# A change to a kernel

A Trainium2 kernel in Tile for eight cores. Each change is traced through the code before it is run; then its result is given, and at the end why.

## The inputs

From the reference program:

~~~python
D_MODEL = 1024
BATCH = 1
SEQ = 256
DEPTH = 1
CHUNK = 64
N_META = 16
META_PAD = CHUNK - N_META
DN_HEADS = 4
DN_DK = 128
DN_DV = 128
DN_QK = DN_HEADS * DN_DK
DN_VW = DN_HEADS * DN_DV
SHORT_CONV = 4
CONV_CH = 512
CONV_WIDTH = 31
IN_SIZES = (DN_QK, DN_QK, DN_VW, DN_HEADS, DN_HEADS, DN_VW, 2 * CONV_CH)
IN_COLS = int(sum(IN_SIZES))
IN_SPLITS = [int(i) for i in np.cumsum(IN_SIZES)[:-1]]
N_EXPERTS = 32
TOP_K = 4
D_FF = 1024
SWIGLU_LIMIT = 7.0
SWIGLU_ALPHA = 1.702
MOE_BLOCK = 256
EPS = 1e-6
kernel_name = "hybrid_deltanet_conformer_moe_block"
_drawn_inputs = setup_float32
def setup_float32(seed: int = 0) -> dict:
    key = jax.random.key(0)
    ks = jax.random.split(key, 32)
    f32 = jnp.float32
    nrm = lambda k, shape, scale: jax.random.normal(k, shape, f32) * scale
    gain = lambda k, shape: 1.0 + 0.02 * jax.random.normal(k, shape, f32)
    L = DEPTH
    dt0 = jnp.exp(jax.random.uniform(ks[5], (L, DN_HEADS), f32, np.log(1e-3), np.log(1e-1)))
    return {
        'x': nrm(ks[0], (BATCH, SEQ, D_MODEL), 1.0),
        'meta_tokens': nrm(ks[1], (N_META, D_MODEL), 1.0),
        'norm_mix_g': gain(ks[2], (L, D_MODEL)),
        'w_in': nrm(ks[3], (L, D_MODEL, IN_COLS), D_MODEL ** -0.5),
        'conv_qkv_w': nrm(ks[4], (L, SHORT_CONV, 2 * DN_QK + DN_VW), SHORT_CONV ** -0.5),
        'a_log': jnp.log(jax.random.uniform(ks[6], (L, DN_HEADS), f32, 1.0, 16.0)),
        'dt_bias': dt0 + jnp.log(-jnp.expm1(-dt0)),
        'dn_norm_g': gain(ks[7], (L, DN_DV)),
        'w_dn_out': nrm(ks[8], (L, DN_VW, D_MODEL), DN_VW ** -0.5),
        'b_glu': nrm(ks[9], (L, 2 * CONV_CH), 0.02),
        'conv_dw_w': nrm(ks[10], (L, CONV_WIDTH, CONV_CH), CONV_WIDTH ** -0.5),
        'conv_dw_b': nrm(ks[11], (L, CONV_CH), 0.02),
        'conv_ln_g': gain(ks[12], (L, CONV_CH)),
        'conv_ln_b': nrm(ks[13], (L, CONV_CH), 0.02),
        'w_conv_out': nrm(ks[14], (L, CONV_CH, D_MODEL), CONV_CH ** -0.5),
        'b_conv_out': nrm(ks[15], (L, D_MODEL), 0.02),
        'w_merge': nrm(ks[16], (L, D_MODEL, 2 * D_MODEL), D_MODEL ** -0.5),
        'b_merge': nrm(ks[17], (L, 2 * D_MODEL), 0.02),
        'w_out': nrm(ks[18], (L, D_MODEL, D_MODEL), D_MODEL ** -0.5),
        'norm_ffn_g': gain(ks[19], (L, D_MODEL)),
        'w_router': nrm(ks[20], (L, D_MODEL, N_EXPERTS), D_MODEL ** -0.5),
        'b_router': nrm(ks[21], (L, N_EXPERTS), 0.01),
        'w_gate_up': nrm(ks[22], (L, N_EXPERTS, D_MODEL, 2 * D_FF), D_MODEL ** -0.5),
        'b_gate_up': nrm(ks[23], (L, N_EXPERTS, 2 * D_FF), 0.02),
        'w_down': nrm(ks[24], (L, N_EXPERTS, D_FF, D_MODEL), D_FF ** -0.5),
        'b_down': nrm(ks[25], (L, N_EXPERTS, D_MODEL), 0.02),
        'final_norm_g': gain(ks[26], (D_MODEL,)),
    }
def setup_float32(seed=0):
    import zlib
    import numpy as np
    out = dict(_drawn_inputs(seed))
    spreads = {}
    factors = {'dn_norm_g': 4.301,
     'b_glu': 3.033,
     'conv_ln_g': 2.762,
     'conv_ln_b': 3.141,
     'b_merge': 5.569,
     'b_router': 2.792,
     'b_gate_up': 5.457,
     'b_down': 6.285,
     'final_norm_g': 7.873,
     'b_conv_out': 6.085}
    for name, (base, spread) in spreads.items():
        noise = np.random.default_rng([zlib.crc32(name.encode()), seed]).standard_normal(out[name].shape)
        drawn = base * np.exp(spread * noise) if base else spread * noise
        out[name] = __import__('jax').numpy.asarray(drawn.astype(out[name].dtype))
    for name, factor in factors.items():
        out[name] = (out[name] * factor).astype(out[name].dtype)
    return out
def setup_inputs():
    return {k: jnp.asarray(v).astype(jnp.bfloat16) for k, v in setup_float32(0).items()}
~~~

## The kernel

This version passes the check below. Parts that the changes do not touch are left out, as marked.

~~~python
from concourse import mybir
import concourse.bass as bass
BF = mybir.dt.bfloat16
F16 = mybir.dt.float16
F32 = mybir.dt.float32
U32 = mybir.dt.uint32
A = mybir.ActivationFunctionType
OP = mybir.AluOpType
EX = ("core_a", "core_b", "hbm")
HEAD = ("core_a", "core_b")
GROUPS = [list(range(8))]
NSYNC = mybir.DependencyInfo(mybir.DependencyClass.NoSync, mybir.DependencyReason.DATA)
SYNC = mybir.DependencyInfo(mybir.DependencyClass.Sync, mybir.DependencyReason.DATA)
DEPTH_DMA = 4
CAP = 64
def input_shard_spec():
    return {
        "w_gate_up": (None, EX, None, None),
        "b_gate_up": (None, EX, None),
        "w_down": (None, EX, None, None),
        "b_down": (None, EX, None),
        "w_dn_out": (None, None, EX),
# ... lines 23 to 32 left out
def kernel(tc, ins, outs):
    nc = tc.nc
    V, S, T, PL = nc.vector, nc.scalar, nc.tensor, nc.gpsimd
    PSUM = bass.MemoryType.PSUM
# ... lines 37 to 43 left out
    pp = st.enter_context(tc.tile_pool(name="pp", bufs=1))
    we = st.enter_context(tc.tile_pool(name="we", bufs=1))
    evp = st.enter_context(tc.tile_pool(name="evp", bufs=2))
    ps = st.enter_context(tc.tile_pool(name="ps", bufs=1, space=PSUM))
    cnt = [0]
    def psum(tag="ps", dt=F32, w=None):
        cnt[0] += 1
        w = w or (512 if dt == F32 else 1024)
        return ps.tile([128, w], dt, name=f"ps{cnt[0]}", tag=tag, bufs=4 if tag == "ps" else 2)
    def mk(pool, shape, dt, name, **k):
        return pool.tile(shape, dt, name=name, **k)
    tbl = S.preload_act_table_set("natural_log_exp_and_others")
    p2acts = []
    def act2(*a, **k):
        i = S.activation(*a, **k)
        tc.add_manual_dep(i.ins, tbl.ins.name, NSYNC, reason="table order")
        p2acts.append(i)
        return i
    pm = tc.tile_pool(name="pm", bufs=1)
    pmx = pm.__enter__()
    p1 = tc.tile_pool(name="p1", bufs=1)
    p1x = p1.__enter__()
    p0 = tc.tile_pool(name="p0", bufs=1)
# ... lines 67 to 75 left out
    wm_src = ins["w_merge"][0].rearrange("(k p) f -> p k f", p=128)
    def wslice(name, src, off, n, tile=None, lo=0):
        t = tile if tile is not None else mk(p1x, [128, 8, n], BF, name)
        ld(t[:, :, lo:lo + n], src[:, :, bass.ds(off, n)])
        return t
# ... lines 81 to 126 left out
    ld(xo[16:32], ins["x"][0, bass.ds(pid * 16 + 128, 16), :])
    bgu = mk(pp, [128, 2048], BF, "bgu")
    bdn = mk(pp, [128, 1024], BF, "bdn")
    wdn = mk(pmx, [128, 4, 128], BF, "wdn")
    wcv = mk(pmx, [128, 8, 128], BF, "wcv")
    wout = mk(pmx, [128, 1024], BF, "wout")
    wr = mk(pp, [128, 8, 32], BF, "wr")
    def late_loads():
        ld(wdn[:], ins["w_dn_out"][0].rearrange("(h p) f -> p h f", p=128))
        ld(wcv[64:128], ins["w_conv_out"][0].rearrange("(r p) f -> p r f", p=64))
        ld(wout[:], ins["w_out"][0])
        ld(wr[:], ins["w_router"][0].rearrange("(k p) e -> p k e", p=128))
        for e in range(4):
            ld(bgu[32 * e:32 * e + 1], ins["b_gate_up"][0, e:e + 1, :])
            ld(bdn[32 * e:32 * e + 1], ins["b_down"][0, e:e + 1, :])
    gusrc = [ins["w_gate_up"][0, e].rearrange("(k p) f -> p k f", p=128) for e in range(4)]
    dnsrc = [ins["w_down"][0, e].rearrange("(k p) f -> p k f", p=128) for e in range(4)]
    stream = []
    WG, WD = {}, {}
    def wload(tile_ap, src):
        d = nc.sync.dma_start(tile_ap, src)
        if len(stream) >= DEPTH_DMA:
            tc.add_manual_dep(d.ins, stream[-DEPTH_DMA].ins.name, SYNC, reason="pace")
        stream.append(d)
    def load_gu(e, pool, slot):
        WG[e] = []
        for k in range(8):
            t = pool.tile([128, 2048], BF, name=f"wg{e}_{k}", tag=f"wg{slot}_{k}")
            for h in range(2):
                wload(t[:, 1024 * h:1024 * h + 1024], gusrc[e][:, k, 1024 * h:1024 * h + 1024])
            WG[e].append(t)
    def load_dn(e, pool, slot):
        kt = []
        for k in range(4):
            t = pool.tile([128, 2, 1024], BF, name=f"wd{e}_{k}", tag=f"wd{slot}_{k}")
            if e < 3:
                for h in range(2):
                    wload(t[:, h], dnsrc[e][:, 2 * k + h])
            kt.append(t)
        if e == 3:
            for h in range(2):
                for k in range(4):
                    wload(kt[k][:, :, 512 * h:512 * h + 512], dnsrc[e][:, 2 * k:2 * k + 2, 512 * h:512 * h + 512])
        WD[e] = lambda k, h: kt[k // 2][:, k % 2, 512 * h:512 * h + 512]
    load_gu(0, we, 0)
    load_dn(0, we, 0)
    late_loads()
    load_gu(1, we, 1)
    identf = mk(pp, [128, 128], F32, "identf")
    PL.memset(identf[:], 0.0)
    PL.affine_select(out=identf[:], in_=identf[:], compare_op=OP.not_equal, fill=1.0, base=0,
                     pattern=[[-1, 128]], channel_multiplier=1)
    ident = mk(pp, [128, 128], BF, "ident")
    V.tensor_copy(ident[:], identf[:])
    identh = mk(pp, [128, 128], F16, "identh")
    V.tensor_copy(identh[:], identf[:])
    onesb = mk(pp, [128, 128], BF, "onesb")
    V.memset(onesb[:], 1.0)
    onesf = mk(pp, [128, 128], F32, "onesf")
    V.memset(onesf[:], 1.0)
# ... lines 187 to 191 left out
    V.memset(cst[:, 2:3], 1.0)
    def col(r, lo=0, hi=128):
        return vec[lo:hi, r:r + 1]
    warm = psum("fil")
    for i in range(70):
        T.matmul(warm[:, 0:128], lhsT=onesb[:], rhs=onesb[:], start=True, stop=True)
    ss = mk(pp, [128, 4], F32, "ss")
    V.memset(ss[:], 1.0)
# ... lines 200 to 206 left out
    rs = mk(pp, [128, 4], F32, "rs")
    def rsqrt_cols(dst, src, pool_exp, scale, eps):
        V.tensor_scalar(dst, src, scale, eps, op0=OP.mult, op1=OP.add)
        PL.tensor_tensor(dst, dst, pool_exp, op=OP.pow)
# ... lines 211 to 226 left out
    for k in range(8):
# ... lines 228 to 233 left out
        else:
            V.tensor_scalar(hnT[:, k, 16:272], p[:, 0:256], col(R_G1 + k), None, op0=OP.mult)
    def mask(name, pool, pattern_sign, strict, dt=F16):
        m = mk(pool, [128, 128], dt, name)
        PL.memset(m[:], 1.0)
        PL.affine_select(out=m[:], in_=m[:], compare_op=OP.is_gt if strict else OP.is_ge, fill=0.0, base=0,
                         pattern=[[pattern_sign, 128]], channel_multiplier=-pattern_sign)
        return m
# ... lines 242 to 247 left out
    def blockmask(name, s, off):
        m = mk(pmx, [128, 128], F16, name)
        n = 128 // s
        if off == 0:
# ... lines 252 to 254 left out
            PL.affine_select(out=v, in_=v, compare_op=OP.is_ge, fill=0.0, base=s - 1,
                             pattern=[[s, n], [0, s]], channel_multiplier=-1)
        else:
            v = m[:].rearrange("p (b w c) -> p b w c", w=2, c=s)
            n2 = n // 2
            PL.memset(m[:], 0.0)
            PL.affine_select(out=v[:, :, 0], in_=nonesh[:].rearrange("p (b w c) -> p b w c", w=2, c=s)[:, :, 0],
                             compare_op=OP.is_ge, fill=0.0, base=-s, pattern=[[-2 * s, n2], [0, s]],
                             channel_multiplier=1)
            PL.affine_select(out=v[:, :, 0], in_=v[:, :, 0], compare_op=OP.is_ge, fill=0.0, base=2 * s - 1,
                             pattern=[[2 * s, n2], [0, s]], channel_multiplier=-1)
        return m
    bd16 = blockmask("bd16", 16, 0)
    mUb = mk(pmx, [128, 128], F16, "mUb")
# ... lines 269 to 281 left out
    def wide(name, m):
        w_ = mk(pmx, [128, 272], F16, name)
        PL.tensor_copy(w_[:, 0:16], m[:, 112:128])
        PL.tensor_copy(w_[:, 16:272].rearrange("p (c f) -> p c f", c=2), m[:].unsqueeze(1).to_broadcast([128, 2, 128]))
        return w_
    wLs, wUb, wbd = wide("wLs", mLs), wide("wUb", mUb), wide("wbd", bd16)
    wid = wide("wid", identh)
    id2 = mk(pmx, [128, 64], BF, "id2")
    for h in range(2):
        PL.tensor_copy(id2[64 * h:64 * h + 64], ident[64 * h:64 * h + 64, 64 * h:64 * h + 64])
    dw = mk(pmx, [128, 16, 64], BF, "dw")
    iota = mk(pp, [128, 128], F32, "iota")
    PL.iota(iota[:], [[1, 128]], base=-1000, channel_multiplier=0, allow_small_or_imprecise_dtypes=True)
    p0.__exit__(None, None, None)
    p2 = tc.tile_pool(name="p2", bufs=1, reuse_waits="tile")
    p2x = p2.__enter__()
    msched = tc.manual_schedule(engines={mybir.EngineType.PE, mybir.EngineType.DVE, mybir.EngineType.Activation})
    msched.__enter__()
    def proj_part(p, w, k0, k1, ntok):
        for k in range(k0, k1):
            T.matmul(p[:, 0:ntok], lhsT=w(k), rhs=hnT[:, k, 272 - ntok:272], start=(k == 0), stop=(k == 7))
    def proj(w, ntok=272, tag="acc"):
        p = psum(tag)
        proj_part(p, w, 0, 8, ntok)
        return p
    def sigmoid(dst, x):
        act2(dst, x, A.Exp, scale=-1.0)
        act2(dst, dst, A.Ln, bias=1.0)
        act2(dst, dst, A.Exp, scale=-1.0)
    def cols(w, lo=0):
        return lambda k: w[:, k, lo:lo + 128]
    CS = (slice(112, 128), slice(128, 256), slice(256, 384))
    LS = (slice(0, 128), slice(128, 256), slice(256, 384))
    W = slice(112, 384)
    C3, C2 = (0, 1, 2), (1, 2)
    def conv4_pre(n, r):
        xin = mk(p1x, [128, 275], F16, f"xin{n}")
        V.memset(xin[:, 0:3], 0.0)
        d = mk(p1x, [128, 4, 128], BF, f"d{n}")
        for j in range(4):
            V.tensor_scalar(d[:, j], ident[:], col(r + j), None, op0=OP.mult)
        return xin, d
    def conv4_mm(xin, d, tag):
        c = psum(tag)
        for j in range(4):
            T.matmul(c[:, 0:272], lhsT=d[:, j], rhs=xin[:, j:j + 272], start=(j == 0), stop=(j == 3))
        return c
    def v3(t):
        return t[:].rearrange("p (c f) -> p c f", c=3)
    def bc3(m, n=3):
        return m[:].unsqueeze(1).to_broadcast([128, n, 128])
    def mm3(lhs, rhs, chunks=C3, tag="ps"):
        p = psum(tag)
        for c in chunks:
            T.matmul(p[:, CS[c]], lhsT=lhs[:, LS[c]], rhs=rhs[:, CS[c]], start=True, stop=True)
        return p
    def accum(first, second, c):
        p = psum()
        for i in c:
            for n_, (l, r_) in enumerate((first, second)):
                T.matmul(p[:, CS[i]], lhsT=l[:] if l is identh else l[:, LS[i]],
                         rhs=r_[:] if r_ is identh else r_[:, CS[i]], start=(n_ == 0), stop=(n_ == 1))
        return p
    def f16(name, tag):
        return mk(p2x, [128, 384], F16, name, tag=tag)
    B = {}
    def gen():
# ... lines 349 to 385 left out
        cps = psum("fil")
        def taps(lo, hi):
            for j in range(lo, hi):
                T.matmul(cps[64:128, 0:256], lhsT=dw[:, j], rhs=uin[:, 16 + 2 * j:272 + 2 * j],
                         start=(j == 0), stop=(j == 15))
# ... lines 391 to 423 left out
        with tc.collective(replica_groups=GROUPS, shared_outs=[every0[:]], sems=1, stream="c0") as cc:
            inc = cc.remote_dma_broadcast_einops(every0[:], mine0[:], remote_sem=cc.sems[0],
                                                 repeat="R p f -> S p R f")
            cc.wait_inc(cc.sems[0], inc, acquire=[every0[:]])
        S.copy(xinq[:, 3:275], pq[:, 0:272])
        vs = mk(p1x, [128, 272], F16, "vs")
# ... lines 430 to 483 left out
        QKT = mk(p2x, [128, 384], F16, "QKT")
# ... lines 485 to 526 left out
        every2 = evp.tile([128, 8, 256], F16, name="every2", tag="ev")
        B["every2"] = every2
        with tc.collective(replica_groups=GROUPS, shared_outs=[every2[64:128]], sems=1, stream="c2") as cc:
            inc = cc.remote_dma_broadcast_einops(every2[64:128], mine2[64:128], remote_sem=cc.sems[0],
                                                 repeat="R p f -> S p R f")
            cc.wait_inc(cc.sems[0], inc, acquire=[every2[64:128]])
        xTo = mk(pp, [128, 8, 32], BF, "xTo")
        B["xTo"] = xTo
# ... lines 535 to 539 left out
    def tok_mm(src, chunks):
        p = psum("fil", dt=F16)
        for c in chunks:
            cs = slice(128 * c, 128 * c + 128)
            T.transpose(p[:, cs], src[:, cs], identh[:])
        return p
    def tok_copy(p, n, name):
        t = mk(p2x, [128, 384], F16, name)
        S.copy(t[:, 0:128 * n], p[:, 0:128 * n])
        return t
    def warm(n, tag="fil"):
        w_ = psum(tag)
        for _ in range(n):
            T.matmul(w_[:, 0:128], lhsT=onesb[:], rhs=onesb[:], start=True, stop=True)
    pieces = gen()
    def fill(n=1):
        for _ in range(n):
            next(pieces, None)
# ... lines 558 to 637 left out
    X = pads["Xa"]
    V.tensor_tensor(X[:, W], wid[:], D[:, W], op=OP.subtract)
    N = []
# ... lines 641 to 669 left out
    Y = f16("Y3", "Ya")
    S.copy(Y[:, 128:384], pY[:, 128:384])
    X = X3
    fill(1)
    for i in range(3):
# ... lines 675 to 681 left out
        if i < 2:
# ... lines 683 to 685 left out
            Y = Yn
        X = Xn
        fill(1)
    def Xc(c):
        t = X3 if c == 0 else X
        return t[:, 128 * c:128 * c + 128]
# ... lines 692 to 753 left out
    with tc.collective(replica_groups=GROUPS, shared_outs=[every1[:]], sems=1, stream="c1") as cc:
        inc = cc.remote_dma_broadcast_einops(every1[:], mine1[:], remote_sem=cc.sems[0], repeat="R p f -> S p R f")
        cc.wait_inc(cc.sems[0], inc, acquire=[every1[:]])
    for _ in pieces:
        pass
# ... lines 759 to 786 left out
    every3 = evp.tile([128, 8, 256], F16, name="every3", tag="ev")
    with tc.collective(replica_groups=GROUPS, shared_outs=[every3[:]], sems=1, stream="c3") as cc:
        inc = cc.remote_dma_broadcast_einops(every3[:], mine3[:].rearrange("p s b c -> p s (b c)"),
                                             remote_sem=cc.sems[0], rearrange="R p S f -> S p R f")
        cc.wait_inc(cc.sems[0], inc, acquire=[every3[:]])
    p2.__exit__(None, None, None)
    p1.__exit__(None, None, None)
    pm.__exit__(None, None, None)
    pc = st.enter_context(tc.tile_pool(name="pc", bufs=1, reuse_waits="tile"))
# ... lines 796 to 815 left out
    for k in range(8):
        T.matmul(prt[0:32, 0:1], lhsT=hsq[:, 32 * k:32 * k + 32], rhs=onesb[:, 0:1], start=(k == 0), stop=(k == 7))
    rs2 = mk(pp, [32, 1], F32, "rs2")
    rsqrt_cols(rs2[:], prt[0:32, 0:1], neghalf[0:32, 0:1], 1.0 / 1024, 1e-6)
    plg = psum()
    for k in range(8):
        T.matmul(plg[0:32, 0:32], lhsT=hg[:, k], rhs=wrf[:, k], start=(k == 0), stop=(k == 7))
    pht = psum(dt=BF)
    for k in range(8):
        T.transpose(pht[0:32, 128 * k:128 * k + 128], hgb[:, k], ident[:])
    mine4 = mk(pc, [32, 1056], BF, "mine4", tag="mine4")
    lg = mk(pp, [32, 32], F32, "lg")
    V.scalar_tensor_tensor(lg[:], plg[0:32, 0:32], rs2[:], brt[:], op0=OP.mult, op1=OP.add)
    m8 = mk(pp, [32, 8], F32, "m8")
    V.max(m8[:], lg[:])
# ... lines 831 to 837 left out
    V.tensor_tensor(rest[:], rest[:], lg[:], op=OP.not_equal)
    S.activation(mine4[:, 0:512], pht[0:32, 0:512], A.Copy, scale=rs2[:])
    V.tensor_scalar(mine4[:, 512:1024], pht[0:32, 512:1024], rs2[:], None, op0=OP.mult)
    es = mk(pp, [32, 1], F32, "es")
    V.scalar_tensor_tensor(e32[:], e32[:], 1.0, rest[:], op0=OP.mult, op1=OP.mult, accum_out=es[:])
    V.reciprocal(es[:], es[:])
    V.tensor_scalar(mine4[:, 1024:1056], e32[:], es[:], None, op0=OP.mult)
    every4 = mk(pc, [128, 2, 1056], BF, "every4", tag="every4")
    with tc.collective(replica_groups=GROUPS, shared_outs=[every4[:]], sems=1, stream="c4") as cc:
        inc = cc.remote_dma_broadcast_einops(every4[:], mine4[:], remote_sem=cc.sems[0],
                                             repeat="R (t p) f -> S (R p) t f", sizes={"t": 2})
        cc.wait_inc(cc.sems[0], inc, acquire=[every4[:]])
    tbl3 = S.preload_act_table_set("silu_and_others")
    for a in p2acts:
        tc.add_manual_dep(tbl3.ins, a.ins.name, NSYNC, reason="table order")
    warm(50)
    gate = mk(pp, [128, 2, 4], F32, "gate")
    V.tensor_copy(gate[:], every4[:, :, bass.ds(pid * 4 + 1024, 4)])
    msk = mk(pp, [128, 2, 4], BF, "msk")
    V.tensor_scalar(msk[:], gate[:], 0.0, None, op0=OP.is_gt)
    ppos = psum("acc")
    T.matmul(ppos[:, 0:4], lhsT=tri[:], rhs=msk[:, 0], start=True, stop=True)
    T.matmul(ppos[:, 4:8], lhsT=tri[:], rhs=msk[:, 1], start=True, stop=False)
    T.matmul(ppos[:, 4:8], lhsT=onesb[:], rhs=msk[:, 0], start=False, stop=True)
    for t in range(2):
        T.matmul(ppos[:, 8:12], lhsT=onesb[:], rhs=msk[:, t], start=(t == 0), stop=(t == 1))
    warm(24, "ps")
    pm_ = mk(pp, [128, 2, 4], F32, "pm_")
    V.scalar_tensor_tensor(pm_[:].rearrange("p t e -> p (t e)"), msk[:].rearrange("p t e -> p (t e)"), -1000.0,
                           ppos[:, 0:8], op0=OP.mult, op1=OP.add)
    sel = mk(pc, [128, 2, 3, 64], BF, "sel")
    for t in range(2):
        V.tensor_tensor(sel[:, t], iota[:, 0:64].unsqueeze(1).to_broadcast([128, 3, 64]),
                        pm_[:, t, 0:3].unsqueeze(2).to_broadcast([128, 3, 64]), op=OP.is_equal)
    cnt_i = mk(pp, [128, 4], U32, "cnt_i")
    V.tensor_copy(cnt_i[:], ppos[:, 8:12])
    cv = [nc.values_load(cnt_i[0:1, e:e + 1], min_val=0, max_val=256) for e in range(4)]
    sel3 = mk(pc, [128, 2, 128], BF, "sel3")
    sg3 = mk(pc, [128, 2, 128], BF, "sg3")
    selg = mk(pc, [128, 2, 3, 2, 64], BF, "selg")
    for t in range(2):
        V.tensor_scalar(sel3[:, t], iota[:], pm_[:, t, 3:4], None, op0=OP.is_equal)
        for d in range(2):
            PL.tensor_tensor(selg[:, t, :, d], sel[:, t], gate[:, t, 0:3].unsqueeze(2).to_broadcast([128, 3, 64]),
                             op=OP.mult)
        PL.tensor_scalar(sg3[:, t], sel3[:, t], gate[:, t, 3:4], 0.0, op0=OP.mult, op1=OP.add)
    wk2 = st.enter_context(tc.tile_pool(name="wk2", bufs=2))
    po5 = []
    ATL = (mybir.EngineType.PE, mybir.EngineType.Activation, mybir.EngineType.DVE, mybir.EngineType.Pool,
           mybir.EngineType.SP)
    class Job:
        def __init__(self, e, xT, gT):
            self.e, self.xT, self.gT = e, xT, gT
    def gather(b, lo, n, dst, src, tag, eng):
        p = psum(tag)
        m = 4 if n == 128 else 2 if n > 64 else 8
        for i in range(m):
            for t in range(2):
                T.matmul(p[:, n * i:n * i + n], lhsT=every4[:, t, (m * b + i) * 128:(m * b + i + 1) * 128],
                         rhs=src(t), start=(t == 0), stop=(t == 1))
        eng(dst[:, m * b:m * b + m, lo:lo + n], p[:, 0:m * n].rearrange("p (b c) -> p b c", b=m))
    def gate_up(j):
        e = j.e
        j.pg = (psum(), psum())
        for q, p in enumerate(j.pg):
            for h in range(2):
                T.matmul(p[64 * h:64 * h + 64, :], lhsT=onesb[32 * e:32 * e + 1, 0:64],
                         rhs=bgu[32 * e:32 * e + 1, 1024 * q + 512 * h:1024 * q + 512 * h + 512],
                         start=True, stop=False, tile_position=(32 * e, 64 * h))
        for k in range(8):
            for q, p in enumerate(j.pg):
                for h in range(2):
                    T.matmul(p[64 * h:64 * h + 64, :], lhsT=j.xT(k),
                             rhs=WG[e][k][:, 1024 * q + 512 * h:1024 * q + 512 * h + 512],
                             start=False, stop=(k == 7))
    def swiglu(pg, pu_, dst):
        g1 = wk2.tile([128, 512], BF, name="g1", bufs=1)
        V.tensor_scalar(g1[:], pg[:], 7.0, None, op0=OP.min)
        S.activation(dst, g1[:], A.Silu, scale=1.702)
        uc_ = wk2.tile([128, 512], BF, name="uc_", bufs=1)
        V.tensor_scalar(uc_[:], pu_[:], -7.0, 7.0, op0=OP.max, op1=OP.min)
        V.scalar_tensor_tensor(dst, uc_[:], 1.0, dst, op0=OP.add, op1=OP.mult)
    def act_(j):
        j.ac = wk2.tile([128, 512], BF, name="sl", tag="sl")
        swiglu(j.pg[0], j.pg[1], j.ac[:])
    def trans(j):
        pt = psum(dt=BF)
        for b in range(4):
            T.transpose(pt[:, 128 * b:128 * b + 128], j.ac[:, 128 * b:128 * b + 128], ident[:])
        j.aT = wk2.tile([128, 512], BF, name="aT", tag="aT")
        S.activation(j.aT[:], pt[:, 0:512], A.Copy, scale=1.0 / 1.702)
    def down(j):
        e = j.e
        py = psum()
        for h in range(2):
            T.matmul(py[64 * h:64 * h + 64, :], lhsT=onesb[32 * e:32 * e + 1, 0:64],
                     rhs=bdn[32 * e:32 * e + 1, 512 * h:512 * h + 512], start=True, stop=False,
                     tile_position=(32 * e, 64 * h))
        for kk in range(8):
            lo = (kk % 4) * 128 + (kk // 4) * 64
            for h in range(2):
                T.matmul(py[64 * h:64 * h + 64, :], lhsT=j.aT[:, lo:lo + 64], rhs=WD[e](kk, h),
                         start=False, stop=(kk == 7))
        j.yE = wk2.tile([128, 512], BF, name="yE", tag="yE")
        S.copy(j.yE[:], py[:])
    def combine(j, first=False):
        for i in range(4):
            for h in range(2):
                b = i + 4 * h
                T.matmul(po5[b // 2][:, 256 * (b % 2):256 * (b % 2) + 256],
                         lhsT=j.yE[64 * h:64 * h + 64, 128 * i:128 * i + 128], rhs=j.gT(h),
                         start=(first and b % 2 == 0), stop=False, skip_group_check=True)
    def gate_t(dst, src, tag, n=2):
        p = psum(tag, dt=BF)
        for t in range(2):
            T.transpose(p[:, 128 * t:128 * t + 128], src(t), ident[:])
        S.copy(dst.rearrange("p (s t q) -> p t s q", t=2, s=8),
               p[:, 0:256].rearrange("p (t s q) -> p t s q", t=2, s=8))
    sox = mk(pc, [128, 2, 64], BF, "sox")
    sgx = mk(pc, [128, 2, 2, 64], BF, "sgx")
    gx = mk(pc, [128, 256], BF, "gx")
    xx = mk(pc, [128, 8, 64], BF, "xx")
    base = mk(pc, [128, 1], F32, "base")
    def more(e, first):
        with tc.If(cv[e] > first):
            V.memset(base[:], float(first))
            with tc.For_i(first, cv[e], 64):
                for t in range(2):
                    V.tensor_scalar(sox[:, t], iota[:, 0:64], base[:], pm_[:, t, e:e + 1], op0=OP.add, op1=OP.is_equal)
                    V.tensor_scalar(sgx[:, t], sox[:, t].unsqueeze(1).to_broadcast([128, 2, 64]),
                                    gate[:, t, e:e + 1], None, op0=OP.mult)
                gather(0, 0, 64, xx, lambda t: sox[:, t], "ps", V.tensor_copy)
                gate_t(gx[:], lambda t: sgx[:, t].rearrange("p a s -> p (a s)"), "ps")
                j = Job(e, lambda k: xx[:, k], lambda h: gx[64 * h:64 * h + 64])
                gate_up(j)
                act_(j)
                trans(j)
                down(j)
                combine(j)
                V.tensor_scalar(base[:], base[:], 64.0, None, op0=OP.add)
    xe = mk(pc, [128, 8, 192], BF, "xe")
    GT = mk(pc, [128, 3, 256], BF, "GT")
    J = [Job(e, lambda k, e=e: xe[:, k, 64 * e:64 * e + 64], lambda h, e=e: GT[64 * h:64 * h + 64, e])
         for e in range(3)]
    for b in range(4):
        gather(b, 0, 192, xe, lambda t: sel[:, t].rearrange("p e s -> p (e s)"), ("acc", "ps")[b % 2],
               V.tensor_copy if b % 2 else S.copy)
    gate_up(J[0])
    act_(J[0])
    for e in range(3):
        gate_t(GT[:, e], lambda t: selg[:, t, e].rearrange("p a s -> p (a s)"), "acc" if e % 2 else "fil")
    x3 = mk(pc, [128, 8, 128], BF, "x3")
    for b in range(2):
        gather(b, 0, 128, x3, lambda t: sel3[:, t], ("acc", "fil")[b], (S.copy, V.tensor_copy)[b])
    GT3 = mk(pc, [128, 256], BF, "GT3")
    gate_t(GT3[:], lambda t: sg3[:, t], "fil")
    trans(J[0])
    gate_up(J[1])
    act_(J[1])
    down(J[0])
    po5.extend([psum("acc"), psum("acc"), psum("fil"), psum("fil")])
    trans(J[1])
    combine(J[0], True)
    more(0, 64)
    load_gu(3, we, 0)
    load_dn(3, we, 0)
    gate_up(J[2])
    act_(J[2])
    down(J[1])
    trans(J[2])
    combine(J[1])
    more(1, 64)
    down(J[2])
    combine(J[2])
    more(2, 64)
    more(3, 128)
    pg3 = [psum() for _ in range(4)]
    for f in range(4):
        T.matmul(pg3[f][:], lhsT=onesb[96:97, :], rhs=bgu[96:97, 512 * f:512 * f + 512], start=True, stop=False,
                 tile_position=(96, 0))
    for k in range(8):
        for f in range(4):
            T.matmul(pg3[f][:], lhsT=x3[:, k], rhs=WG[3][k][:, 512 * f:512 * f + 512], start=False, stop=(k == 7))
    aT3 = []
    for f in range(2):
        a3 = wk2.tile([128, 512], BF, name="a3", tag="sl")
        swiglu(pg3[f], pg3[2 + f], a3[:])
        pt = psum(dt=BF)
        for b in range(4):
            T.transpose(pt[:, 128 * b:128 * b + 128], a3[:, 128 * b:128 * b + 128], ident[:])
        t3 = wk2.tile([128, 512], BF, name="t3", tag="aT")
        S.activation(t3[:], pt[:, 0:512], A.Copy, scale=1.0 / 1.702)
        aT3 += [t3[:, 128 * b:128 * b + 128] for b in range(4)]
    every5 = []
    for h in range(2):
        py = psum()
        T.matmul(py[:], lhsT=onesb[96:97, :], rhs=bdn[96:97, 512 * h:512 * h + 512], start=True, stop=False,
                 tile_position=(96, 0))
        for k in range(8):
            T.matmul(py[:], lhsT=aT3[k], rhs=WD[3](k, h), start=False, stop=(k == 7))
        y3 = wk2.tile([128, 512], BF, name="y3", tag="yE")
        for i in range(2):
            (S.copy, V.tensor_copy)[i](y3[:, 256 * i:256 * i + 256], py[:, 256 * i:256 * i + 256])
        mine5 = mk(pc, [128, 8, 4, 32], BF, f"mine5{h}")
        for i in range(2):
            for b in range(4 * h + 2 * i, 4 * h + 2 * i + 2):
                T.matmul(po5[b // 2][:, 256 * (b % 2):256 * (b % 2) + 256], lhsT=y3[:, 128 * (b - 4 * h):128 * (b - 4 * h) + 128],
                         rhs=GT3[:], start=False, stop=True, skip_group_check=True)
            (S.copy, V.tensor_copy)[i](mine5[:, :, 2 * i:2 * i + 2].rearrange("p s b c -> p b s c"),
                                       po5[2 * h + i][:].rearrange("p (b s c) -> p b s c", b=2, s=8))
        ev5 = evp.tile([128, 8, 128], BF, name=f"every5{h}", tag="ev")
        every5.append(ev5)
        with tc.collective(replica_groups=GROUPS, shared_outs=[ev5[:]], sems=1, stream=f"c5{h}") as cc:
            inc = cc.remote_dma_broadcast_einops(ev5[:], mine5[:].rearrange("p s b c -> p s (b c)"),
                                                 remote_sem=cc.sems[0], rearrange="R p S f -> S p R f")
            cc.wait_inc(cc.sems[0], inc, acquire=[ev5[:]])
    warm(40, "ps")
    pf = psum()
    for h in range(2):
        for r in range(8):
            T.matmul(pf[:, 128 * h:128 * h + 128], lhsT=ident[:], rhs=every5[h][:, r], start=(r == 0), stop=(r == 7))
    oT = mk(pp, [128, 8, 32], F32, "oT")
    V.tensor_tensor(oT[:], pf[:, 0:256].rearrange("p (k c) -> p k c", k=8), hT[:], op=OP.add)
    fsq = mk(pp, [128, 256], BF, "fsq")
    S.activation(fsq[:], oT[:].rearrange("p k c -> p (k c)"), A.Square)
    og = mk(pp, [128, 8, 32], BF, "og")
    V.tensor_tensor(og[:], oT[:], vec[:, R_GF:R_GF + 8].unsqueeze(2).to_broadcast([128, 8, 32]), op=OP.mult)
    pfs = psum()
    for k in range(8):
        T.matmul(pfs[0:32, 0:1], lhsT=fsq[:, 32 * k:32 * k + 32], rhs=onesb[:, 0:1], start=(k == 0), stop=(k == 7))
    rs6 = mk(pp, [32, 1], F32, "rs6")
    rsqrt_cols(rs6[:], pfs[0:32, 0:1], neghalf[0:32, 0:1], 1.0 / 1024, 1e-6)
    pft = psum(dt=BF)
    for k in range(8):
        T.transpose(pft[0:32, 128 * k:128 * k + 128], og[:, k], ident[:])
    mine6 = [mk(pc, [32, 512], BF, f"mine6{h}") for h in range(2)]
    S.activation(mine6[0][:], pft[0:32, 0:512], A.Copy, scale=rs6[:])
    V.tensor_scalar(mine6[1][:], pft[0:32, 512:1024], rs6[:], None, op0=OP.mult)
    msched.__exit__(None, None, None)
    osrc = outs[0][0].rearrange("(t p) d -> p t d", p=128)
    for h in range(2):
        every6 = mk(pc, [128, 2, 512], BF, f"every6{h}", tag=f"every6{h}")
        with tc.collective(replica_groups=GROUPS, shared_outs=[every6[:]], sems=1, stream=f"c6{h}") as cc:
            inc = cc.remote_dma_broadcast_einops(every6[:], mine6[h][:], remote_sem=cc.sems[0],
                                                 repeat="R (t p) f -> S (R p) t f", sizes={"t": 2})
            cc.wait_inc(cc.sems[0], inc, acquire=[every6[:]])
        (nc.sync, nc.scalar)[h].dma_start(osrc[:, :, 512 * h:512 * h + 512], every6[:])
    st.close()
~~~

## The check

Each version is built for the chip and then run in the instruction-level simulator with its race detector on. The run must end, and the outputs must be finite and agree with the reference within bounds. A version can fail by a data race, a semaphore race, a deadlock, NaN or inf, wrong values, a read of memory that it has not written, or a refusal by the build. The simulator fills memory that was never written with NaN and refuses most reads of bytes that still belong to an earlier tile. Tile gives a tile its slot at its first write; tiles of one tag take their slots in the order in which the code first writes them, while other ready work may be reordered; a deadlock over slots is found when the kernel is built.

## Change 1, to the kernel above

~~~diff
--- before.py
+++ after.py
@@ -159,14 +159,9 @@
         kt = []
         for k in range(4):
             t = pool.tile([128, 2, 1024], BF, name=f"wd{e}_{k}", tag=f"wd{slot}_{k}")
-            if e < 3:
-                for h in range(2):
-                    wload(t[:, h], dnsrc[e][:, 2 * k + h])
+            for h in range(2):
+                wload(t[:, h], dnsrc[e][:, 2 * k + h])
             kt.append(t)
-        if e == 3:
-            for h in range(2):
-                for k in range(4):
-                    wload(kt[k][:, :, 512 * h:512 * h + 512], dnsrc[e][:, 2 * k:2 * k + 2, 512 * h:512 * h + 512])
         WD[e] = lambda k, h: kt[k // 2][:, k % 2, 512 * h:512 * h + 512]
     load_gu(0, we, 0)
     load_dn(0, we, 0)
@@ -290,8 +285,8 @@
     for h in range(2):
         PL.tensor_copy(id2[64 * h:64 * h + 64], ident[64 * h:64 * h + 64, 64 * h:64 * h + 64])
     dw = mk(pmx, [128, 16, 64], BF, "dw")
-    iota = mk(pp, [128, 128], F32, "iota")
-    PL.iota(iota[:], [[1, 128]], base=-1000, channel_multiplier=0, allow_small_or_imprecise_dtypes=True)
+    iota = mk(pp, [128, 64], F32, "iota")
+    PL.iota(iota[:], [[1, 64]], base=-1000, channel_multiplier=0, allow_small_or_imprecise_dtypes=True)
     p0.__exit__(None, None, None)
     p2 = tc.tile_pool(name="p2", bufs=1, reuse_waits="tile")
     p2x = p2.__enter__()
@@ -850,6 +845,8 @@
     tbl3 = S.preload_act_table_set("silu_and_others")
     for a in p2acts:
         tc.add_manual_dep(tbl3.ins, a.ins.name, NSYNC, reason="table order")
+    xx = mk(pc, [128, 8, 64], BF, "xx")
+    PL.memset(xx[:], 0.0)
     warm(50)
     gate = mk(pp, [128, 2, 4], F32, "gate")
     V.tensor_copy(gate[:], every4[:, :, bass.ds(pid * 4 + 1024, 4)])
@@ -865,26 +862,23 @@
     pm_ = mk(pp, [128, 2, 4], F32, "pm_")
     V.scalar_tensor_tensor(pm_[:].rearrange("p t e -> p (t e)"), msk[:].rearrange("p t e -> p (t e)"), -1000.0,
                            ppos[:, 0:8], op0=OP.mult, op1=OP.add)
-    sel = mk(pc, [128, 2, 3, 64], BF, "sel")
+    sel = mk(pc, [128, 2, 4, 64], BF, "sel")
     for t in range(2):
-        V.tensor_tensor(sel[:, t], iota[:, 0:64].unsqueeze(1).to_broadcast([128, 3, 64]),
-                        pm_[:, t, 0:3].unsqueeze(2).to_broadcast([128, 3, 64]), op=OP.is_equal)
+        V.tensor_tensor(sel[:, t], iota[:].unsqueeze(1).to_broadcast([128, 4, 64]),
+                        pm_[:, t].unsqueeze(2).to_broadcast([128, 4, 64]), op=OP.is_equal)
     cnt_i = mk(pp, [128, 4], U32, "cnt_i")
     V.tensor_copy(cnt_i[:], ppos[:, 8:12])
     cv = [nc.values_load(cnt_i[0:1, e:e + 1], min_val=0, max_val=256) for e in range(4)]
-    sel3 = mk(pc, [128, 2, 128], BF, "sel3")
-    sg3 = mk(pc, [128, 2, 128], BF, "sg3")
-    selg = mk(pc, [128, 2, 3, 2, 64], BF, "selg")
-    for t in range(2):
-        V.tensor_scalar(sel3[:, t], iota[:], pm_[:, t, 3:4], None, op0=OP.is_equal)
-        for d in range(2):
-            PL.tensor_tensor(selg[:, t, :, d], sel[:, t], gate[:, t, 0:3].unsqueeze(2).to_broadcast([128, 3, 64]),
-                             op=OP.mult)
-        PL.tensor_scalar(sg3[:, t], sel3[:, t], gate[:, t, 3:4], 0.0, op0=OP.mult, op1=OP.add)
+    po5 = [psum("acc"), psum("acc"), psum("fil"), psum("fil")]
+    for p in po5:
+        T.matmul(p[:], lhsT=onesb[:], rhs=xx[:].rearrange("p a b -> p (a b)"), start=True, stop=False,
+                 skip_group_check=True)
+    selg = mk(pc, [128, 2, 4, 2, 64], BF, "selg")
+    for d in range(2):
+        PL.tensor_tensor(selg[:, :, :, d].rearrange("p t e s -> p (t e) s"),
+                         sel[:].rearrange("p t e s -> p (t e) s"),
+                         gate[:].rearrange("p t e -> p (t e)").unsqueeze(2).to_broadcast([128, 8, 64]), op=OP.mult)
     wk2 = st.enter_context(tc.tile_pool(name="wk2", bufs=2))
-    po5 = []
-    ATL = (mybir.EngineType.PE, mybir.EngineType.Activation, mybir.EngineType.DVE, mybir.EngineType.Pool,
-           mybir.EngineType.SP)
     class Job:
         def __init__(self, e, xT, gT):
             self.e, self.xT, self.gT = e, xT, gT
@@ -917,16 +911,16 @@
         uc_ = wk2.tile([128, 512], BF, name="uc_", bufs=1)
         V.tensor_scalar(uc_[:], pu_[:], -7.0, 7.0, op0=OP.max, op1=OP.min)
         V.scalar_tensor_tensor(dst, uc_[:], 1.0, dst, op0=OP.add, op1=OP.mult)
-    def act_(j):
-        j.ac = wk2.tile([128, 512], BF, name="sl", tag="sl")
+    def act_(j, ac=None):
+        j.ac = ac or wk2.tile([128, 512], BF, name="sl", tag="sl")
         swiglu(j.pg[0], j.pg[1], j.ac[:])
-    def trans(j):
+    def trans(j, aT=None):
         pt = psum(dt=BF)
         for b in range(4):
             T.transpose(pt[:, 128 * b:128 * b + 128], j.ac[:, 128 * b:128 * b + 128], ident[:])
-        j.aT = wk2.tile([128, 512], BF, name="aT", tag="aT")
+        j.aT = aT or wk2.tile([128, 512], BF, name="aT", tag="aT")
         S.activation(j.aT[:], pt[:, 0:512], A.Copy, scale=1.0 / 1.702)
-    def down(j):
+    def down(j, yE=None):
         e = j.e
         py = psum()
         for h in range(2):
@@ -938,15 +932,15 @@
             for h in range(2):
                 T.matmul(py[64 * h:64 * h + 64, :], lhsT=j.aT[:, lo:lo + 64], rhs=WD[e](kk, h),
                          start=False, stop=(kk == 7))
-        j.yE = wk2.tile([128, 512], BF, name="yE", tag="yE")
+        j.yE = yE or wk2.tile([128, 512], BF, name="yE", tag="yE")
         S.copy(j.yE[:], py[:])
-    def combine(j, first=False):
+    def combine(j):
         for i in range(4):
             for h in range(2):
                 b = i + 4 * h
                 T.matmul(po5[b // 2][:, 256 * (b % 2):256 * (b % 2) + 256],
                          lhsT=j.yE[64 * h:64 * h + 64, 128 * i:128 * i + 128], rhs=j.gT(h),
-                         start=(first and b % 2 == 0), stop=False, skip_group_check=True)
+                         start=False, stop=False, skip_group_check=True)
     def gate_t(dst, src, tag, n=2):
         p = psum(tag, dt=BF)
         for t in range(2):
@@ -956,106 +950,109 @@
     sox = mk(pc, [128, 2, 64], BF, "sox")
     sgx = mk(pc, [128, 2, 2, 64], BF, "sgx")
     gx = mk(pc, [128, 256], BF, "gx")
-    xx = mk(pc, [128, 8, 64], BF, "xx")
     base = mk(pc, [128, 1], F32, "base")
-    def more(e, first):
-        with tc.If(cv[e] > first):
-            V.memset(base[:], float(first))
-            with tc.For_i(first, cv[e], 64):
-                for t in range(2):
-                    V.tensor_scalar(sox[:, t], iota[:, 0:64], base[:], pm_[:, t, e:e + 1], op0=OP.add, op1=OP.is_equal)
-                    V.tensor_scalar(sgx[:, t], sox[:, t].unsqueeze(1).to_broadcast([128, 2, 64]),
-                                    gate[:, t, e:e + 1], None, op0=OP.mult)
-                gather(0, 0, 64, xx, lambda t: sox[:, t], "ps", V.tensor_copy)
-                gate_t(gx[:], lambda t: sgx[:, t].rearrange("p a s -> p (a s)"), "ps")
-                j = Job(e, lambda k: xx[:, k], lambda h: gx[64 * h:64 * h + 64])
-                gate_up(j)
-                act_(j)
-                trans(j)
-                down(j)
-                combine(j)
+    acx = mk(pc, [128, 512], BF, "acx")
+    aTx = mk(pc, [128, 512], BF, "aTx")
+    def more_in(e, first):
+        for t in range(2):
+            V.tensor_scalar(sox[:, t], iota[:], first, pm_[:, t, e:e + 1], op0=OP.add, op1=OP.is_equal)
+        gather(0, 0, 64, xx, lambda t: sox[:, t], "ps", V.tensor_copy)
+        for t in range(2):
+            V.tensor_scalar(sgx[:, t], sox[:, t].unsqueeze(1).to_broadcast([128, 2, 64]), gate[:, t, e:e + 1], None,
+                            op0=OP.mult)
+        gate_t(gx[:], lambda t: sgx[:, t].rearrange("p a s -> p (a s)"), "ps")
+        j = Job(e, lambda k: xx[:, k], lambda h: gx[64 * h:64 * h + 64])
+        gate_up(j)
+        act_(j, acx)
+        return j
+    def more_out(j):
+        trans(j, aTx)
+        down(j, acx)
+        combine(j)
+        with tc.If(cv[j.e] > 128):
+            V.memset(base[:], 128.0)
+            with tc.For_i(128, cv[j.e], 64):
+                i = more_in(j.e, base[:])
+                trans(i, aTx)
+                down(i, acx)
+                combine(i)
                 V.tensor_scalar(base[:], base[:], 64.0, None, op0=OP.add)
-    xe = mk(pc, [128, 8, 192], BF, "xe")
-    GT = mk(pc, [128, 3, 256], BF, "GT")
+    def more(e):
+        with tc.If(cv[e] > 64):
+            more_out(more_in(e, 64.0))
+    xe = mk(pc, [128, 8, 256], BF, "xe")
+    GT = mk(pc, [128, 4, 256], BF, "GT")
     J = [Job(e, lambda k, e=e: xe[:, k, 64 * e:64 * e + 64], lambda h, e=e: GT[64 * h:64 * h + 64, e])
-         for e in range(3)]
+         for e in range(4)]
     for b in range(4):
-        gather(b, 0, 192, xe, lambda t: sel[:, t].rearrange("p e s -> p (e s)"), ("acc", "ps")[b % 2],
+        gather(b, 0, 256, xe, lambda t: sel[:, t].rearrange("p e s -> p (e s)"), "ps",
                V.tensor_copy if b % 2 else S.copy)
+    more(0)
     gate_up(J[0])
     act_(J[0])
-    for e in range(3):
-        gate_t(GT[:, e], lambda t: selg[:, t, e].rearrange("p a s -> p (a s)"), "acc" if e % 2 else "fil")
-    x3 = mk(pc, [128, 8, 128], BF, "x3")
-    for b in range(2):
-        gather(b, 0, 128, x3, lambda t: sel3[:, t], ("acc", "fil")[b], (S.copy, V.tensor_copy)[b])
-    GT3 = mk(pc, [128, 256], BF, "GT3")
-    gate_t(GT3[:], lambda t: sg3[:, t], "fil")
+    for e in range(4):
+        gate_t(GT[:, e], lambda t: selg[:, t, e].rearrange("p a s -> p (a s)"), "ps")
     trans(J[0])
+    more(1)
     gate_up(J[1])
     act_(J[1])
+    load_gu(3, we, 0)
     down(J[0])
-    po5.extend([psum("acc"), psum("acc"), psum("fil"), psum("fil")])
+    load_dn(3, we, 0)
     trans(J[1])
-    combine(J[0], True)
-    more(0, 64)
-    load_gu(3, we, 0)
-    load_dn(3, we, 0)
+    combine(J[0])
+    more(2)
     gate_up(J[2])
     act_(J[2])
     down(J[1])
     trans(J[2])
     combine(J[1])
-    more(1, 64)
+    with tc.If(cv[3] > 64):
+        j3 = more_in(3, 64.0)
+    gate_up(J[3])
+    act_(J[3])
     down(J[2])
+    trans(J[3])
     combine(J[2])
-    more(2, 64)
-    more(3, 128)
-    pg3 = [psum() for _ in range(4)]
-    for f in range(4):
-        T.matmul(pg3[f][:], lhsT=onesb[96:97, :], rhs=bgu[96:97, 512 * f:512 * f + 512], start=True, stop=False,
-                 tile_position=(96, 0))
-    for k in range(8):
-        for f in range(4):
-            T.matmul(pg3[f][:], lhsT=x3[:, k], rhs=WG[3][k][:, 512 * f:512 * f + 512], start=False, stop=(k == 7))
-    aT3 = []
-    for f in range(2):
-        a3 = wk2.tile([128, 512], BF, name="a3", tag="sl")
-        swiglu(pg3[f], pg3[2 + f], a3[:])
-        pt = psum(dt=BF)
-        for b in range(4):
-            T.transpose(pt[:, 128 * b:128 * b + 128], a3[:, 128 * b:128 * b + 128], ident[:])
-        t3 = wk2.tile([128, 512], BF, name="t3", tag="aT")
-        S.activation(t3[:], pt[:, 0:512], A.Copy, scale=1.0 / 1.702)
-        aT3 += [t3[:, 128 * b:128 * b + 128] for b in range(4)]
+    with tc.If(cv[3] > 64):
+        more_out(j3)
     every5 = []
+    py = psum()
     for h in range(2):
-        py = psum()
-        T.matmul(py[:], lhsT=onesb[96:97, :], rhs=bdn[96:97, 512 * h:512 * h + 512], start=True, stop=False,
-                 tile_position=(96, 0))
-        for k in range(8):
-            T.matmul(py[:], lhsT=aT3[k], rhs=WD[3](k, h), start=False, stop=(k == 7))
-        y3 = wk2.tile([128, 512], BF, name="y3", tag="yE")
-        for i in range(2):
-            (S.copy, V.tensor_copy)[i](y3[:, 256 * i:256 * i + 256], py[:, 256 * i:256 * i + 256])
-        mine5 = mk(pc, [128, 8, 4, 32], BF, f"mine5{h}")
-        for i in range(2):
-            for b in range(4 * h + 2 * i, 4 * h + 2 * i + 2):
-                T.matmul(po5[b // 2][:, 256 * (b % 2):256 * (b % 2) + 256], lhsT=y3[:, 128 * (b - 4 * h):128 * (b - 4 * h) + 128],
-                         rhs=GT3[:], start=False, stop=True, skip_group_check=True)
-            (S.copy, V.tensor_copy)[i](mine5[:, :, 2 * i:2 * i + 2].rearrange("p s b c -> p b s c"),
-                                       po5[2 * h + i][:].rearrange("p (b s c) -> p b s c", b=2, s=8))
-        ev5 = evp.tile([128, 8, 128], BF, name=f"every5{h}", tag="ev")
+        T.matmul(py[64 * h:64 * h + 64, :], lhsT=onesb[96:97, 0:64], rhs=bdn[96:97, 512 * h:512 * h + 512],
+                 start=True, stop=False, tile_position=(96, 64 * h))
+    j = J[3]
+    for kk in range(8):
+        lo = (kk % 4) * 128 + (kk // 4) * 64
+        for h in range(2):
+            T.matmul(py[64 * h:64 * h + 64, :], lhsT=j.aT[:, lo:lo + 64], rhs=WD[3](kk, h), start=False,
+                     stop=(kk == 7))
+    y3 = wk2.tile([128, 512], BF, name="y3", tag="yE")
+    for i in range(2):
+        (S.copy, V.tensor_copy)[i](y3[:, 256 * i:256 * i + 256], py[:, 256 * i:256 * i + 256])
+    mine5 = [mk(pc, [128, 8, 4, 32], BF, f"mine5{i}") for i in range(2)]
+    for i in range(2):
+        for h in range(2):
+            b0 = 4 * h + 2 * i
+            for b in (b0, b0 + 1):
+                T.matmul(po5[b // 2][:, 256 * (b % 2):256 * (b % 2) + 256],
+                         lhsT=y3[64 * h:64 * h + 64, 128 * (b % 4):128 * (b % 4) + 128], rhs=j.gT(h),
+                         start=False, stop=True, skip_group_check=True)
+            (S.copy, V.tensor_copy)[h](mine5[i][:, :, 2 * h:2 * h + 2].rearrange("p s b c -> p b s c"),
+                                       po5[b0 // 2][:].rearrange("p (b s c) -> p b s c", b=2, s=8))
+        ev5 = evp.tile([128, 8, 128], BF, name=f"every5{i}", tag="ev")
         every5.append(ev5)
-        with tc.collective(replica_groups=GROUPS, shared_outs=[ev5[:]], sems=1, stream=f"c5{h}") as cc:
-            inc = cc.remote_dma_broadcast_einops(ev5[:], mine5[:].rearrange("p s b c -> p s (b c)"),
+        with tc.collective(replica_groups=GROUPS, shared_outs=[ev5[:]], sems=1, stream=f"c5{i}") as cc:
+            inc = cc.remote_dma_broadcast_einops(ev5[:], mine5[i][:].rearrange("p s b c -> p s (b c)"),
                                                  remote_sem=cc.sems[0], rearrange="R p S f -> S p R f")
             cc.wait_inc(cc.sems[0], inc, acquire=[ev5[:]])
     warm(40, "ps")
     pf = psum()
-    for h in range(2):
+    pf4 = pf[:, 0:256].rearrange("p (h i c) -> p i h c", h=2, i=2)
+    for i in range(2):
         for r in range(8):
-            T.matmul(pf[:, 128 * h:128 * h + 128], lhsT=ident[:], rhs=every5[h][:, r], start=(r == 0), stop=(r == 7))
+            T.matmul(pf4[:, i], lhsT=ident[:], rhs=every5[i][:, r].rearrange("p (h c) -> p h c", h=2),
+                     start=(r == 0), stop=(r == 7))
     oT = mk(pp, [128, 8, 32], F32, "oT")
     V.tensor_tensor(oT[:], pf[:, 0:256].rearrange("p (k c) -> p k c", k=8), hT[:], op=OP.add)
     fsq = mk(pp, [128, 256], BF, "fsq")
~~~

### Trace

1. Hunks in order.
 - `load_dn`: expert 3 now loads `wd0_k` per `(k, h)` like the others.
 - `iota`: 128 to 64 columns.
 - `xx` moved up, `PL.memset(xx[:], 0.0)` added.
 - `sel` gains expert 3; `sel3`, `sg3`, `x3`, `GT3`, `ATL` go; `po5` (2 `acc`, 2 `fil` banks) is allocated early and written with a zero matmul; `selg` is [128,2,4,2,64].
 - `act_`, `trans`, `down` take optional tiles; `combine` never starts a group.
 - `more` splits into `more_in`/`more_out` with `acx`, `aTx`; the loop begins at 128.
 - Main order: `more(e)` before each job, expert 3 as a 64-slot job, its overflow split over two `If` blocks.
 - Tail: one `py` with column halves, `mine5` split by `i`, `pf` written through `pf4`.

2. Do the new DMAs cover `WD[3]`? For k=0, h=0,1 they write `t[:, 0]` and `t[:, 1]` from rows 0 and 1; k=3 writes rows 6 and 7. The reader takes `kt[k // 2][:, k % 2, 512*h...]`, so kk=7 reads `kt[3][:,1]`. All bytes are written.

3. Does 64-column `iota` still select correctly? It holds -1000..-937. `pm_` is position-1000 for chosen tokens and position (at least 0) otherwise. `sel` catches 0..63. With 64.0 added, the range is -936..-873, positions 64..127; base 128 gives 128..191; base 192 gives 192..255, ending at -745. An unchosen token never matches. The `tri` definition is left out, but its use is unchanged. One immediate and one fp32 pointer scalar, or two fp32 pointers in the loop, respect the Trainium skill's rule (VectorE page) that two pointer scalars share a dtype. Every later printed use of `iota` fits in 64 columns.

4. Is `xx` written before the zero matmuls read it? The memset covers [128,8,64] and `rhs=xx[:].rearrange("p a b -> p (a b)")` is 512 columns under the same tile name, so Tile orders Pool before PE. Later `V.tensor_copy` into `xx` inside an `If` is a write after that read on the same tile, also tracked. `onesb` is finite, so the products are 0.

5. Can the four early `po5` banks starve anything? Banks: `ps` 4, `acc` 2, `fil` 2, total 8. The second `acc` request may need the bank of `ppos`; its readers, `pm_` and `V.tensor_copy(cnt_i...)`, precede in DVE order, and they depend on no `po5` matmul. `warm(50)` used `fil` and has no later reader. After that line, `gather`, `gate_t`, `gate_up`, `trans`, `down`, `warm(40, "ps")`, `pf`, `pfs`, `pft` all name `ps` or default to it. No later tile asks for `acc` or `fil`. That closes the slot question for those tags.

6. Does accumulation with `start=False` everywhere work? The zero matmul has start=True over 128 partitions and 512 columns, so it clears and sets every bit and writes 0. Per the Trainium skill's PSUM page, a following matmul without the first flag adds where the bit is set. Nothing later starts in those four banks. If an `If` is skipped, the bits are unaffected.
 Row tiles: `yE[64*h...]` goes to bank `b//2` with b=i+4h: h=0 reaches only `po5[0..1]`, h=1 only `po5[2..3]`. The skill's row-tile collision between h=0 and h=1 therefore does not arise. The final matmuls use `y3[64*h...]` with b in 4h+2i.., the same split. The full-array zeroing is separated from the first `combine` by four gathers whose copies go through other engines, and by `gate_up`, `act_` and `trans`, on which `combine` depends through `yE`.

7. Shapes of the widened gather: n=256 gives m=2; p columns 0..255 and 256..511, exactly a bank. b=0 fills `xe` rows 0,1, b=3 rows 6,7. Group i=1 starts after i=0 has finished both t. `J[3]` reads `xe[:, k, 192:256]`. Correct.

8. `selg[:, :, :, d]`: strides t=512, e=128, s=1, so `(t e)` merges at stride 128, count 8. `sel` merges at 64, `gate` at 1. SBUF operands only, so GpSimd is legal. `gate_t` reads `selg[:, t, e]` as 128 columns, both copies d=0,1 written. `GT` rows 0..63 and 64..127 duplicate the slots, as `gT(h)` wants.

9. Are `acx` and `aTx` overwritten too soon? In `more_in`, `swiglu` writes `acx`; `trans` reads it into PSUM; `down(j, acx)` writes `yE` there only after matmuls on `aTx`, which depend on those transposes. `combine` reads `acx` and `gx`. The nested loop then rewrites `sox`, `xx`, `gx`, `acx` after those reads; Tile tracks the named tiles. `ac or wk2.tile(...)` rests on a tile object being true; no printed line suggests otherwise.

10. Expert 3's split: the first `If(cv[3] > 64)` leaves `acx` and `gx` live; between the blocks only `gate_up(J[3])`, `act_`, `down(J[2])`, `trans(J[3])`, `combine(J[2])` run, and these use `wk2`, `xe`, `GT`. `xx` and `sox` are no longer needed. The second `If` tests the same register, so a read occurs only where the write occurred. The PSUM pair `j.pg` is consumed by `act_` in the first block, so no `ps` bank is carried across.

11. Weights: are slot 0 tiles replaced while still wanted? `more(0)` now precedes `gate_up(J[0])`, and `load_gu(3, we, 0)` comes after both; `load_dn(3, we, 0)` follows `down(J[0])`. All readers of `WG[0]`, `WD[0]` are earlier in the text. SP waits there for PE work that depends on nothing later on SP. `WG[3]` exists before `more_in(3, ...)`. `load_gu(2)`, `load_dn(1)` and `load_dn(2)` are in left-out lines.

12. `wk2` rotation, two buffers: `aT` for J[2] waits on `down(J[0])`, earlier; J[3] waits on `down(J[1])`, earlier. `yE`: `down(J[2])` reuses J[0]'s, after `combine(J[0])`; `y3` reuses J[1]'s, after `combine(J[1])`. `sl` likewise follows `trans`. `g1` and `uc_` are consumed inside each `swiglu`. No circular wait.

13. Tail. `py` for h=0,1 fills halves at partitions 0 and 64; bias uses row 96, column 64h, each group on its own quadrants, so the second start clears nothing of the first. `mine5[i]`: i=0 takes `po5[0]`, `po5[2]`; i=1 takes `po5[1]`, `po5[3]`; block index 2h+j. On receipt `pf4[:, i]` puts (h, 64) at 128h+64i, so k=4h+2i+j, matching `oT`. The i=0 sums are complete before i=1's start clears the bank's bits.

14. Space: additions are sel 256, selg 512, xe 1024, GT 512, acx 1024, aTx 1024, y/mine unchanged; removals iota 256, sel3 512, sg3 512, x3 2048, GT3 512. Net +512 bytes per partition, small.

15. Weighing: no step ended in a fault. The riskiest new access is the read of `acx` and `gx` in the second `If(cv[3] > 64)`, closed by both blocks testing the same value and by nothing writing those tiles in between. Residual risk lies in how the builder handles nested `If`/loop blocks and slots. The forecast is that the version passes.

Verdict before the run: it passes the check (chance of passing: 81 in 100).

### Result

The version passed the check.

## Why change 1 passed

A near version deadlocked:

~~~text
concourse.bass_interp.DeadlockException: Deadlock detected!
Tile aT_1910 (needed by I-1833, BassTileConditionalBlock from kernel.py::979) is waiting for a slot of tag 'aT' (without tag= or offset=, a tile's tag is its name) of pool 'wk2' (bufs=2); only 1 of that tag's slots is held (by aT_1831), but this control-flow block can't start until as many are free as its body uses.
Tile wd3_0_2153 (needed by I-2154, InstDMACopy from kernel.py::147) is waiting for a slot of tag 'wd0_0' of pool 'we' (bufs=1); all of that tag's slots are held by wd0_0_205.
[cut]
~~~

From that version to this one:

~~~diff
--- before.py
+++ after.py
@@ -912,14 +912,14 @@
         V.tensor_scalar(uc_[:], pu_[:], -7.0, 7.0, op0=OP.max, op1=OP.min)
         V.scalar_tensor_tensor(dst, uc_[:], 1.0, dst, op0=OP.add, op1=OP.mult)
-    def act_(j):
-        j.ac = wk2.tile([128, 512], BF, name="sl", tag="sl")
+    def act_(j, ac=None):
+        j.ac = ac or wk2.tile([128, 512], BF, name="sl", tag="sl")
         swiglu(j.pg[0], j.pg[1], j.ac[:])
-    def trans(j):
+    def trans(j, aT=None):
         pt = psum(dt=BF)
         for b in range(4):
             T.transpose(pt[:, 128 * b:128 * b + 128], j.ac[:, 128 * b:128 * b + 128], ident[:])
-        j.aT = wk2.tile([128, 512], BF, name="aT", tag="aT")
+        j.aT = aT or wk2.tile([128, 512], BF, name="aT", tag="aT")
         S.activation(j.aT[:], pt[:, 0:512], A.Copy, scale=1.0 / 1.702)
-    def down(j):
+    def down(j, yE=None):
         e = j.e
         py = psum()
@@ -933,5 +933,5 @@
                 T.matmul(py[64 * h:64 * h + 64, :], lhsT=j.aT[:, lo:lo + 64], rhs=WD[e](kk, h),
                          start=False, stop=(kk == 7))
-        j.yE = wk2.tile([128, 512], BF, name="yE", tag="yE")
+        j.yE = yE or wk2.tile([128, 512], BF, name="yE", tag="yE")
         S.copy(j.yE[:], py[:])
     def combine(j):
@@ -952,4 +952,6 @@
     gx = mk(pc, [128, 256], BF, "gx")
     base = mk(pc, [128, 1], F32, "base")
+    acx = mk(pc, [128, 512], BF, "acx")
+    aTx = mk(pc, [128, 512], BF, "aTx")
     def more_in(e, first):
         for t in range(2):
@@ -962,9 +964,9 @@
         j = Job(e, lambda k: xx[:, k], lambda h: gx[64 * h:64 * h + 64])
         gate_up(j)
-        act_(j)
+        act_(j, acx)
         return j
     def more_out(j):
-        trans(j)
-        down(j)
+        trans(j, aTx)
+        down(j, acx)
         combine(j)
         with tc.If(cv[j.e] > 128):
@@ -972,6 +974,6 @@
             with tc.For_i(128, cv[j.e], 64):
                 i = more_in(j.e, base[:])
-                trans(i)
-                down(i)
+                trans(i, aTx)
+                down(i, acx)
                 combine(i)
                 V.tensor_scalar(base[:], base[:], 64.0, None, op0=OP.add)
~~~

The easiest place to break was slot supply for the new conditional blocks. `more(1)`, `more(2)` and the first `tc.If(cv[3] > 64)` are entered while the main jobs still hold rotating `wk2` tiles, and expert 3's overflow job spans two blocks. The message states what holds up this block at tag `aT`: it "can't start until as many are free as its body uses".

In the near version `more_out` and its loop called `trans` and `down` bare, so the nested bodies drew `aT` (and `sl`, `yE`) tiles from `wk2`. Its message shows a conditional block waiting for tag `aT`, with `bufs=2` and one slot held by `aT_1831`. The block contains two `aT` requests, one in `more_out` and one in its loop, so it needs both slots. The holder's reader, `down` of the main job, stands after the block in the manual order, so neither can move. The load waiting for `wd0_0` is likely a consequence: `wd0_0_205` is still to be read by the stuck `down(J[0])`.

This version passes `acx` and `aTx`, single tiles of pool `pc` made outside the blocks, through `trans(j, aTx)`, `down(j, acx)` and `act_(j, acx)`. The bodies then ask `wk2` only for `g1` and `uc_`, one buffer each, consumed within `swiglu`. Reusing `acx` as yE is sound because the transposes read it first.

On a chip. No chip run of this version is shown, and a pass in the simulator leaves that open.

The trace in hindsight. The forecast was right. Step 9 came closest, tracing reuse of `acx` and `aTx`, but as an overwriting question. Step 12 tested only the main jobs' rotation and never asked what slots a conditional block needs before it starts; that is the rule which decided the near version, so "No circular wait" was reached without the deciding test.

Step 14's "Net +512 bytes per partition" holds: the additions named total 256+512+1024+512+1024+1024 = 4352 and the removals 256+512+512+2048+512 = 3840. 

The pass settles step 9's guess about tile truth and step 15's doubt about blocks. Step 11 left `load_gu(2)` to unseen lines.

To carry over. When a Tile change puts jobs inside conditional or loop blocks under a fixed schedule, count for each tag the slots the whole block, nested bodies included, needs at its start against those held by tiles whose readers come after it.
